# A change to a kernel

A Trainium2 kernel in Tile. Each change is traced through the code before it is run; then its result is given, and at the end why.

## The reference

~~~python
import jax, jax.numpy as jnp
from jax import lax
import numpy as np
D_MODEL = 1024
BATCH = 1
SEQ = 1024
DEPTH = 1
N_MEM = 256
D_MIX = D_MODEL
POOL_WIDTH = D_MIX // 2
POOL_WINDOWS = (2, 4, 8, 16)
POOL_GROUPS = len(POOL_WINDOWS)
POOL_GROUP_DIM = POOL_WIDTH // POOL_GROUPS
SGU_WIDTH = D_MIX - POOL_WIDTH
SGU_HEADS = 4
SGU_HEAD_DIM = SGU_WIDTH // SGU_HEADS
CHUNK = 128
D_IN_PROJ = POOL_WIDTH + 2 * SGU_WIDTH
XATTN_HEADS = 4
XATTN_HEAD_DIM = D_MODEL // XATTN_HEADS
D_FF = 2816
CONV_WIDTH = 3
EPS = 1e-6
kernel_name = "hybrid_pool_sgu_memxattn_convffn"
def rmsnorm(x, g):
    xf = x.astype(jnp.float32)
    y = xf * lax.rsqrt(jnp.mean(xf * xf, axis=-1, keepdims=True) + EPS)
    return (y * g.astype(jnp.float32)).astype(x.dtype)
def layernorm_nobias(x, g):
    xf = x.astype(jnp.float32)
    mu = jnp.mean(xf, axis=-1, keepdims=True)
    xc = xf - mu
    y = xc * lax.rsqrt(jnp.mean(xc * xc, axis=-1, keepdims=True) + EPS)
    return (y * g.astype(jnp.float32)).astype(x.dtype)
def pool_mixer(p, pool_w, pool_scale):
    B, S, _ = p.shape
    pf = p.astype(jnp.float32)
    c = jnp.pad(jnp.cumsum(pf, axis=1), ((0, 0), (1, 0), (0, 0)))
    t = jnp.arange(S)
    diffs = []
    for gi, win in enumerate(POOL_WINDOWS):
        sl = slice(gi * POOL_GROUP_DIM, (gi + 1) * POOL_GROUP_DIM)
        cg = c[..., sl]
        prev = jnp.pad(cg, ((0, 0), (win - 1, 0), (0, 0)))[:, :S]
        count = jnp.minimum(t + 1, win).astype(jnp.float32)[None, :, None]
        diffs.append((cg[:, 1:] - prev) / count - pf[..., sl])
    d = jnp.stack(diffs, axis=2).astype(p.dtype)
    y = jnp.einsum('bsgc,gcd->bsgd', d, pool_w).reshape(B, S, POOL_WIDTH)
    return y * pool_scale
def sgu_mixer(u, v, sgu_g, sgu_w, sgu_b):
    B, S, _ = u.shape
    vn = layernorm_nobias(v, sgu_g)
    vc = vn.reshape(B, S // CHUNK, CHUNK, SGU_HEADS, SGU_HEAD_DIM)
    mask = jnp.tril(jnp.ones((CHUNK, CHUNK), dtype=bool))
    w_masked = jnp.where(mask[None], sgu_w, jnp.zeros_like(sgu_w))
    z = jnp.einsum('hts,bnshd->bnthd', w_masked, vc) + sgu_b.T[:, :, None]
    return u * z.reshape(B, S, SGU_WIDTH)
def mem_cross_attention(xn, mem, mem_g, wq, wk, wv, wo):
    B, S, _ = xn.shape
    memn = rmsnorm(mem, mem_g)
    q = (xn @ wq).reshape(B, S, XATTN_HEADS, XATTN_HEAD_DIM)
    k = (memn @ wk).reshape(B, N_MEM, XATTN_HEADS, XATTN_HEAD_DIM)
    v = (memn @ wv).reshape(B, N_MEM, XATTN_HEADS, XATTN_HEAD_DIM)
    s = jnp.einsum('bshd,bmhd->bhsm', q, k).astype(jnp.float32) * (XATTN_HEAD_DIM ** -0.5)
    pr = jax.nn.softmax(s, axis=-1).astype(v.dtype)
    o = jnp.einsum('bhsm,bmhd->bshd', pr, v).reshape(B, S, D_MODEL)
    return o @ wo
def conv_ffn(xn, w_up, conv_w, conv_b, w_down):
    S = xn.shape[1]
    h = xn @ w_up
    hp = jnp.pad(h, ((0, 0), (CONV_WIDTH - 1, 0), (0, 0)))
    hc = conv_b + sum(conv_w[k] * hp[:, k:k + S] for k in range(CONV_WIDTH))
    gate, val = jnp.split(hc, 2, axis=-1)
    return (jax.nn.silu(gate) * val) @ w_down
def setup_inputs(seed: int = 0) -> dict:
    key = jax.random.key(seed)
    ks = jax.random.split(key, 24)
    f32 = jnp.float32
    n = lambda k, shape, s: (jax.random.normal(k, shape, f32) * s)
    gain = lambda k, shape: 1.0 + 0.05 * jax.random.normal(k, shape, f32)
    L = DEPTH
    return {
        "x": jax.random.normal(ks[0], (BATCH, SEQ, D_MODEL), f32),
        "mem": jax.random.normal(ks[1], (BATCH, N_MEM, D_MODEL), f32),
        "norm_mix_g": gain(ks[2], (L, D_MODEL)),
        "w_in": n(ks[3], (L, D_MODEL, D_IN_PROJ), D_MODEL ** -0.5),
        "pool_w": n(ks[4], (L, POOL_GROUPS, POOL_GROUP_DIM, POOL_GROUP_DIM), POOL_GROUP_DIM ** -0.5),
        "pool_scale": 1.0 + 0.1 * jax.random.normal(ks[5], (L, POOL_WIDTH), f32),
        "sgu_g": gain(ks[6], (L, SGU_WIDTH)),
        "sgu_w": n(ks[7], (L, SGU_HEADS, CHUNK, CHUNK), CHUNK ** -0.5),
        "sgu_b": 1.0 + 0.05 * jax.random.normal(ks[8], (L, SGU_HEADS, CHUNK), f32),
        "w_out": n(ks[9], (L, D_MIX, D_MODEL), D_MIX ** -0.5),
        "norm_xattn_g": gain(ks[10], (L, D_MODEL)),
        "mem_norm_g": gain(ks[11], (L, D_MODEL)),
        "wq": n(ks[12], (L, D_MODEL, D_MODEL), D_MODEL ** -0.5),
        "wk": n(ks[13], (L, D_MODEL, D_MODEL), D_MODEL ** -0.5),
        "wv": n(ks[14], (L, D_MODEL, D_MODEL), D_MODEL ** -0.5),
        "wo": n(ks[15], (L, D_MODEL, D_MODEL), D_MODEL ** -0.5),
        "norm_ffn_g": gain(ks[16], (L, D_MODEL)),
        "w_up": n(ks[17], (L, D_MODEL, 2 * D_FF), D_MODEL ** -0.5),
        "conv_w": n(ks[18], (L, CONV_WIDTH, 2 * D_FF), CONV_WIDTH ** -0.5),
        "conv_b": n(ks[19], (L, 2 * D_FF), 0.02),
        "w_down": n(ks[20], (L, D_FF, D_MODEL), D_FF ** -0.5),
        "final_norm_g": gain(ks[21], (D_MODEL,)),
    }
def reference(x, mem, norm_mix_g, w_in, pool_w, pool_scale, sgu_g, sgu_w, sgu_b, w_out,
              norm_xattn_g, mem_norm_g, wq, wk, wv, wo,
              norm_ffn_g, w_up, conv_w, conv_b, w_down, final_norm_g):
    h = x
    for l in range(DEPTH):
        xn = rmsnorm(h, norm_mix_g[l])
        proj = xn @ w_in[l]
        p = proj[..., :POOL_WIDTH]
        uv = jax.nn.gelu(proj[..., POOL_WIDTH:], approximate=False)
        u, v = uv[..., :SGU_WIDTH], uv[..., SGU_WIDTH:]
        y_pool = pool_mixer(p, pool_w[l], pool_scale[l])
        y_sgu = sgu_mixer(u, v, sgu_g[l], sgu_w[l], sgu_b[l])
        h = h + jnp.concatenate([y_pool, y_sgu], axis=-1) @ w_out[l]
        xn = rmsnorm(h, norm_xattn_g[l])
        h = h + mem_cross_attention(xn, mem, mem_norm_g[l], wq[l], wk[l], wv[l], wo[l])
        xn = rmsnorm(h, norm_ffn_g[l])
        h = h + conv_ffn(xn, w_up[l], conv_w[l], conv_b[l], w_down[l])
    return rmsnorm(h, final_norm_g)
_drawn_inputs = setup_inputs
def setup_inputs(seed=0):
    import zlib
    import numpy as np
    out = dict(_drawn_inputs(seed))
    spreads = {}
    factors = {'sgu_g': 4.086,
     'sgu_b': 3.144,
     'norm_xattn_g': 8.0,
     'mem_norm_g': 8.0,
     'conv_b': 27.457,
     'norm_ffn_g': 8.0}
    for name, (base, spread) in spreads.items():
        noise = np.random.default_rng([zlib.crc32(name.encode()), seed]).standard_normal(out[name].shape)
        drawn = base * np.exp(spread * noise) if base else spread * noise
        out[name] = __import__('jax').numpy.asarray(drawn.astype(out[name].dtype))
    for name, factor in factors.items():
        out[name] = (out[name] * factor).astype(out[name].dtype)
    return out
~~~

## The kernel

This version passes the check below. Lines that stand in the diff are not repeated here, as marked.

~~~python
from contextlib import ExitStack
import concourse.bass as bass
import concourse.tile as tile
from concourse import mybir
from concourse.masks import make_identity
from concourse._compat import with_exitstack
F32 = mybir.dt.float32
F32R = mybir.dt.float32r
AF = mybir.ActivationFunctionType
ALU = mybir.AluOpType
AX = mybir.AxisListType
ET = mybir.EngineType
P = 128
D = 1024
S = 1024
M = 256
NT = S // P
KT = D // P
DFF = 2816
NF = DFF // P
EPS = 1e-6
WINDOWS = (2, 4, 8, 16)
NPAR = 8 * 4 + 4 + 4 + 44 * 4
@with_exitstack
# ... lines 25 to 31 stand in the diff
    res = [pool.tile([P, D], F32, name=f"res{i}") for i in range(NT)]
    rawb = [pool.tile([P, 1024], F32, name=f"raw{i}") for i in range(2)]
    wb = [pool.tile([P, 1024], F32R, name=f"wb{i}") for i in range(4)]
    tb = [None] * 4
    ident = pool.tile([P, P], F32, name="ident")
    ones = pool.tile([P, P], F32, name="ones")
    par = pool.tile([P, NPAR], F32, name="par")
    small = pool.tile([P, 192], F32, name="small")
    keep = pool.tile([P, 32], F32, name="keep")
    mhalf = pool.tile([P, 1], F32, name="mhalf")
    inv = pool.tile([P, 16], F32, name="inv")
    def renew_half(i, h, dt):
        hslot[i, h] = pool.tile([P, 1024], dt, tag=f"h{i}_{h}", name=f"h{i}_{h}")
    def renew_temp(i, dt):
        tb[i] = pool.tile([P, 1024], dt, tag=f"tb{i}", name=f"tb{i}")
    def renew_misc(dt):
        return pool.tile([P, 1024], dt, tag="misc", name="misc")
    def half(i, h):
        if i < 12:
            return slot[i][:, h * 1024 : (h + 1) * 1024]
        return hslot[i, h]
    def quarter(s, k):
        return half(s, k % 4 // 2)[:, k % 2 * 512 : k % 2 * 512 + 512]
    for i in range(12, 16):
        for h in range(2):
            renew_half(i, h, F32)
    for i in range(4):
        renew_temp(i, F32)
    misc = renew_misc(F32R)
    def f32(ap):
        return ap.bitcast(F32)
    def big():
        return psum.tile([P, 1024], F32, tag="big", name="big")
    def sm():
        return psum.tile([P, 512], F32, tag="sm", name="sm", bufs=4)
    pg1, pgm, pg2, pg2s = (par[:, 8 * i : 8 * i + 8] for i in range(4))
    psg = par[:, 32:36]
    pps = par[:, 36:40]
    pconv = par[:, 40:216].rearrange("p (f c) -> p f c", c=4)
    nsmall = [0]
    def tiny(n=1):
        if nsmall[0] + n > 192:
            nsmall[0] = 0
        i = nsmall[0]
        nsmall[0] += n
        return small[:, i : i + n]
    raws = [list(rawb)]
    nraw = [0]
    def raw():
        r = raws[0][nraw[0] % len(raws[0])]
        nraw[0] += 1
        return r
    nw = [0]
    def wpair():
        i = nw[0] % 2
        nw[0] += 1
        return wb[2 * i], wb[2 * i + 1]
    nt = [0]
    trange = [[0, 1, 2, 3]]
    def temp():
# ... lines 92 to 103 stand in the diff
        if scale is None:
            nc.scalar.copy(hi, src)
            nc.vector.tensor_tensor(lo, src, f32(hi), ALU.subtract)
        else:
            nc.scalar.activation(hi, src, AF.Copy, scale=scale)
            nc.vector.scalar_tensor_tensor(lo, src, scale, f32(hi), ALU.mult, ALU.subtract)
    def load(dst, src):
        nc.sync.dma_start(dst, src)
    def rstd_row(src, r, junk=None):
        ss, v = tiny(), tiny()
        nc.scalar.activation(temp() if junk is None else junk, src, AF.Square, accum_out=ss)
# ... lines 115 to 131 stand in the diff
        return v(4 * t + k // 4), v(4 * t + 2 + k // 4)
    vw = lambda k: tuple(slot[s + k // 4].rearrange("p (k n) -> p k n", k=4)[:, k % 4] for s in (8, 10))
    raws[0] = [half(s, h) for s in (12, 13, 14, 15) for h in (0, 1)] + list(rawb)
    def xload(t, kp):
        r = raw().rearrange("p (k n) -> p k n", k=2)
        load(r, a["xT"][t, kp])
        return r
    def xsplit(t, kp, r):
        for j in range(2):
            k = 2 * kp + j
            hi, lo = xT(t, k)
            split(r[:, j], hi, lo, pg1[:, k : k + 1])
    def vsplit(kp, r):
        for j in range(2):
            hi, lo = vw(2 * kp + j)
            split(r[:, j], hi, lo)
    rx, rv = [], []
    for kp in range(4):
        rx.append(xload(0, kp))
        r = raw().rearrange("p (k n) -> p k n", k=2)
        load(r, a["w_v"][kp])
        rv.append(r)
    load(par[:, 24:NPAR], a["params"][:, 24:NPAR])
    for i in range(4):
        load(res[i], a["x"][i])
    rxb = [xload(1, 0), xload(1, 1)]
    for kp in range(4):
        xsplit(0, kp, rx[kp])
        vsplit(kp, rv[kp])
    rxb += [xload(1, 2), xload(1, 3)]
    for i in range(4, 8):
        load(res[i], a["x"][i])
    raws[0] = list(rawb)
    nraw[0] = 0
    vps = [sm() for _ in range(4)]
    for k in range(KT):
        wh, wl = vw(k)
        xh, xl = xT(0, k)
        for t in range(4):
            c = slice(t * P, (t + 1) * P)
            mm3(vps[t], xh[:, c], xl[:, c], wh, wl, k == 0, k == KT - 1)
    rstd1 = [rstd_row(res[i], keep[:, i : i + 1]) for i in range(4)]
    for kp in range(4):
        xsplit(1, kp, rxb[kp])
    rstd1 += [rstd_row(res[i], keep[:, i : i + 1]) for i in range(4, 8)]
    vn = [quarter(12 + i // 4, i) for i in range(8)]
    def v_norm(i, ps):
        nc.scalar.activation(vn[i], ps, AF.Gelu, scale=rstd1[i])
        st, mv, vr, rs = tiny(6), tiny(2), tiny(), tiny()
        nc.vector.bn_stats(st, vn[i])
        nc.vector.bn_aggr(mv, st)
        nc.vector.tensor_scalar(vr, mv[:, 1:2], EPS, None, ALU.add)
        nc.gpsimd.tensor_tensor(rs, vr, mhalf, ALU.pow)
        nc.vector.tensor_scalar(vn[i], vn[i], mv[:, 0:1], rs, ALU.subtract, ALU.mult)
    for i in range(4):
        v_norm(i, vps[i])
    sgw = half(14, 0)[:, 0:512].rearrange("p (h t) -> p h t", h=4)
    sgb = half(14, 0)[:, 512:1024]
    load(sgw, a["sgu_w"])
    load(sgb, a["sgu_b"].broadcast_to([P, 512]))
    nc.gpsimd.affine_select(
        out=sgw, in_=sgw, pattern=[[0, 4], [1, P]], compare_op=ALU.is_ge, fill=0.0, base=0, channel_multiplier=-1
    )
    for i in range(4, 8, 2):
        b = big()
        for j in range(2):
            c = slice((i + j - 4) * P, (i + j - 3) * P)
            for k in range(KT):
                xh, xl = xT(1, k)
# ... lines 201 to 216 stand in the diff
        s = 12 if c >= 2 else 14
        return half(s, c % 2), half(s + 1, c % 2)
    def in_proj(m):
        wh, wl = stream(a["w_pu"][m], 8)
        b = big()
        for t in range(2):
            for k in range(KT):
# ... lines 224 to 231 stand in the diff
        z = temp()
        for q in range(2):
            zp = sm()
            for j in range(4):
                c = 4 * q + j
                mm(zp[:, j * P : (j + 1) * P], vn[c][:, h * P : (h + 1) * P], sgw[:, h], True, True)
            nc.vector.scalar_tensor_tensor(
                z[:, q * 512 : (q + 1) * 512].rearrange("p (c t) -> p c t", c=4),
                zp.rearrange("p (c t) -> p c t", c=4),
                psg[:, h : h + 1],
                sgb[:, h * P : (h + 1) * P].rearrange("p (o t) -> p o t", o=1).broadcast_to([P, 4, P]),
                ALU.mult,
                ALU.add,
            )
        nc.vector.tensor_tensor(z, z, u, ALU.mult)
        split(z, *yT(4 + h))
    plw = misc.rearrange("p (s g d) -> p s g d", s=2, g=4)
    r = raw()
    load(r[:, :512], a["pool_w"])
    split(r[:, :512], misc[:, :512], misc[:, 512:])
    def window(g, b):
        win = WINDOWS[g]
        p = tb[1]
        nc.vector.tensor_tensor(p, b, R, ALU.mult)
        src, w, n = p, 1, 0
        bufs = yT(g)
        while w < win:
            dst = bufs[n % 2]
            nc.gpsimd.tensor_copy(dst[:, :w], src[:, :w])
            nc.vector.tensor_tensor(dst[:, w:], src[:, w:], src[:, : S - w], ALU.add)
            src, w, n = dst, 2 * w, n + 1
        e = win - 1
        nc.vector.tensor_tensor(src[:, :e], src[:, :e], inv[:, :e], ALU.mult)
        nc.vector.tensor_tensor(src[:, :e], src[:, :e], p[:, :e], ALU.subtract)
        nc.vector.scalar_tensor_tensor(src[:, e:], src[:, e:], 1.0 / win, p[:, e:], ALU.mult, ALU.subtract)
        split(src, tb[2], tb[3])
    def pool_out(g):
        s = 12 if g >= 2 else 14
        renew_half(s, g % 2, F32R)
        renew_half(s + 1, g % 2, F32R)
        b = big()
        for t in range(2):
            c = slice(t * 512, (t + 1) * 512)
            mm3(b[:, c], plw[:, 0, g], plw[:, 1, g], tb[2][:, c], tb[3][:, c], True, True)
        split(b, *yT(g), pps[:, g : g + 1])
    def wo_at(n, c):
        i = (c + 4) % 8
        v = lambda s: slot[s].rearrange("p (k n) -> p k n", k=4)[:, i % 4]
        return v(4 * n + i // 4), v(4 * n + 2 + i // 4)
    def wo_load(n, kp):
        r = raw()
        load(r.rearrange("p (k n) -> p k n", k=2), a["w_out"][n, kp])
        i = (2 * kp + 4) % 8
        split(r, half(4 * n + i // 4, (i % 4) // 2), half(4 * n + 2 + i // 4, (i % 4) // 2))
    renew_temp(2, F32R)
    renew_temp(3, F32R)
    pending = None
    for g in (3, 2, 1, 0):
        b = in_proj(4 + (3 - g))
        if g == 0:
            for kp in (2, 3, 0, 1):
                wo_load(0, kp)
        if pending is not None:
            pool_out(pending)
        window(g, b)
        pending = g
    def add_res(i, n, ps):
        r = res[i][:, n * 512 : (n + 1) * 512]
        nc.vector.tensor_tensor(r, r, ps, ALU.add)
    def mix_out(ps, n, i, cs, start, stop):
        c_ = slice(i * P, (i + 1) * P)
        for c in cs:
            yh, yl = yT(c)
            wh, wl = wo_at(n, c)
            mm3(ps, yh[:, c_], yl[:, c_], wh, wl, start and c == cs[0], stop and c == cs[-1])
    sgu_c, pool_c = (4, 5, 6, 7), (3, 2, 1, 0)
    first = [sm() for _ in range(4)]
    for i in range(4):
        mix_out(first[i], 0, i, sgu_c, True, False)
    pool_out(0)
    renew_temp(2, F32)
    renew_temp(3, F32)
    misc = renew_misc(F32)
    trange[0] = [0, 1, 2, 3]
    for i in range(4):
        mix_out(first[i], 0, i, pool_c, False, True)
        add_res(i, 0, first[i])
    for kp in (2, 3, 0, 1):
        wo_load(1, kp)
    for i in range(4, 8):
        ps = sm()
        mix_out(ps, 0, i, sgu_c + pool_c, True, True)
        add_res(i, 0, ps)
    memT = [slot[s].rearrange("p (k m) -> p k m", k=8) for s in (0, 1)]
    kT = [slot[s].rearrange("p (k m) -> p k m", k=8) for s in (2, 3)]
    vT = [slot[s].rearrange("p (k m) -> p k m", k=8) for s in (4, 5)]
    Rm = misc[:, :256]
    def mem_prepare():
        for q in range(2):
            r = raw().rearrange("p (k m) -> p k m", k=4)
            load(r, a["memT"][:, 4 * q : 4 * q + 4])
# ... lines 333 to 345 stand in the diff
    rstd2 = []
    for i in range(8):
        ps = sm()
# ... lines 349 to 358 stand in the diff
            for j in range(2):
                wh, wl = stream(w[2 * q + j], 8)
                for k in range(KT):
                    mm3(b[:, j * M : (j + 1) * M], wh[:, k], wl[:, k], memT[0][:, k], memT[1][:, k], k == 0, k == KT - 1)
            t = temp()[:, :512]
            nc.vector.tensor_tensor(
                t.rearrange("p (j m) -> p j m", j=2),
                b.rearrange("p (j m) -> p j m", j=2),
                Rm.rearrange("p (o m) -> p o m", o=1).broadcast_to([P, 2, M]),
                ALU.mult,
            )
            t = t.rearrange("p (j m) -> p j m", j=2)
# ... lines 371 to 387 stand in the diff
        for q in range(2):
            b = sm()
            for j in range(4):
                k = 4 * q + j
                transpose(b[:, j * P : (j + 1) * P], src[:, k * P : (k + 1) * P])
            b = b.rearrange("p (k t) -> p k t", k=4)
            split(b, hi[:, 4 * q : 4 * q + 4], lo[:, 4 * q : 4 * q + 4])
    x2 = {}
    def x2_turn(i):
        t = temp()
        nc.vector.tensor_scalar(t, res[i], rstd2[i], None, ALU.mult)
# ... lines 399 to 404 stand in the diff
        xh, xl = x2.pop(i)
        for n in range(2):
            c = slice(n * 512, (n + 1) * 512)
            for k in range(KT):
                ah, al = Aw(k)
                mm3(b[:, c], xh[:, k], xl[:, k], ah[:, c], al[:, c], k == 0, k == KT - 1)
        nm, sums, rc = tiny(4), tiny(4), tiny(4)
        nc.vector.tensor_reduce(nm, b.rearrange("p (h m) -> p h m", h=4), AX.X, ALU.max, negate=True)
        p = temp()
        for h in range(4):
            c = slice(h * M, (h + 1) * M)
            nc.scalar.activation(p[:, c], b[:, c], AF.Exp, bias=nm[:, h : h + 1], accum_out=sums[:, h : h + 1])
        nc.vector.reciprocal(rc, sums)
        p3 = p.rearrange("p (h m) -> p h m", h=4)
        nc.vector.tensor_tensor(
            p3, p3, rc.rearrange("p (h o) -> p h o", o=1).broadcast_to([P, 4, M]), ALU.mult
        )
# ... lines 422 to 428 stand in the diff
        if i + 2 < 8:
            x2_turn(i + 2)
        if 1 <= i < 7:
            p_turn(i - 1)
    def B_at(n, hm):
        if n == 0:
            s = (10, 11) if hm < 4 else (12, 13)
        else:
# ... lines 437 to 443 stand in the diff
            for j in range(2):
                mm3(b, vT[0][:, 2 * h + j, c], vT[1][:, 2 * h + j, c], wh[:, j], wl[:, j], j == 0, j == 1)
            split(b, *B_at(n, 2 * h + mt))
    B_head(0, 0)
    p_turn(6)
    B_head(0, 1)
    B_head(0, 2)
    p_turn(7)
    B_head(0, 3)
    def attn_out(n, i):
        b = sm()
        ph, pl = PT(i)
        for hm in range(8):
            bh, bl = B_at(n, hm)
            mm3(b, ph[:, hm], pl[:, hm], bh, bl, hm == 0, hm == 7)
        add_res(i, n, b)
    for i in range(8):
        if i == 7:
            B_head(1, 0)
            B_head(1, 1)
# ... lines 464 to 476 stand in the diff
        r = rstd_row(res[i], keep[:, i : i + 1], t)
        nc.vector.scalar_tensor_tensor(t, res[i], r, g3, ALU.mult, ALU.mult)
        xs[i] = t
    def x3_turn(i):
        src = xs.pop(i)
        c = slice((i % 4) * P, (i % 4 + 1) * P)
        for q in range(2):
            b = sm()
            for j in range(4):
# ... lines 486 to 575 stand in the diff
    col = lambda v: np.asarray(v).reshape(-1, P).T
    w_in, conv_w, conv_b = (np.asarray(v)[0] for v in (w_in, conv_w, conv_b))
    x, mem = np.asarray(x)[0], np.asarray(mem)[0]
    cols = lambda w: w.reshape(8, P, -1, P).transpose(2, 1, 0, 3)
    w_p = cols(w_in[:, :512])
    conv = np.stack([conv_w[0], conv_w[1], conv_w[2], conv_b], axis=-1)
    g2 = col(norm_xattn_g[0])
    return {
        "params": np.concatenate(
            [col(norm_mix_g[0]), col(mem_norm_g[0]), g2, g2, col(sgu_g[0]), col(pool_scale[0]),
             conv.reshape(44, P, 4).transpose(1, 0, 2).reshape(P, 176)], axis=1),
        "x": x.reshape(8, P, D),
        "xT": x.T.reshape(4, 2, P, 2, 512).transpose(3, 0, 2, 1, 4),
        "w_v": w_in[:, 1024:].reshape(4, 2, P, 512).transpose(0, 2, 1, 3),
        "w_pu": np.concatenate([cols(w_in[:, 512:1024]), w_p[::-1]], axis=0),
        "pool_w": np.asarray(pool_w)[0].transpose(1, 0, 2).reshape(P, 512),
        "sgu_w": np.asarray(sgu_w)[0].transpose(2, 0, 1),
        "sgu_b": np.asarray(sgu_b)[0].reshape(1, 512),
        "w_out": np.asarray(w_out)[0].reshape(4, 2, P, 2, 512).transpose(3, 0, 2, 1, 4),
        "memT": mem.T.reshape(8, P, M).transpose(1, 0, 2),
        "mem": mem.reshape(2, P, D),
        "wk": cols(np.asarray(wk)[0]),
        "wv": cols(np.asarray(wv)[0]),
        "wqT": cols(np.asarray(wq)[0].T),
        "wo": np.asarray(wo)[0].reshape(4, 2, P, 2, 512).transpose(3, 0, 2, 1, 4),
        "g3": np.asarray(norm_ffn_g)[0].reshape(1, D),
        "w_up": cols(np.asarray(w_up)[0]),
        "w_down": np.asarray(w_down)[0].reshape(NF, P, D),
        "gF": np.asarray(final_norm_g).reshape(1, D),
    }
def kernel(**inputs):
    import numpy as _np
    import concourse.bacc as _bacc
    import concourse.tile as _tile
    from concourse.bass_utils import run_bass_kernel_spmd as _run
    nc = _bacc.Bacc("TRN2", target_bir_lowering=False, num_devices=1)
    arrays, aps = {}, {}
    for name, v in _layout(**inputs).items():
        v = _np.ascontiguousarray(v)
        arrays[f"in_{name}_dram"] = v
        aps[name] = nc.dram_tensor(f"in_{name}_dram", v.shape, mybir.dt.from_np(v.dtype), kind="ExternalInput").ap()
    out = nc.dram_tensor("out_0_dram", (S, D), F32, kind="ExternalOutput").ap()
    with _tile.TileContext(nc) as tc:
        kernel_body(tc, aps, out)
    r = _run(nc, [arrays], core_ids=[0])
    return r.results[0]["out_0_dram"].reshape(1, S, D)
~~~

## The check

Each version is built for the chip and then run in the instruction-level simulator with its race detector on. The run must end, and the outputs must be finite and agree with the reference within bounds. A version can fail by a data race, a semaphore race, a deadlock, NaN or inf, wrong values, a read of memory that it has not written, or a refusal by the build. The simulator fills memory that was never written with NaN and refuses most reads of bytes that still belong to an earlier tile. Tile gives a tile its slot at its first write; tiles of one tag take their slots in the order in which the code first writes them, while other ready work may be reordered; a deadlock over slots is found when the kernel is built.

## Change 1, to the kernel above

~~~diff
--- before.py
+++ after.py
@@ -25,7 +25,10 @@
 def kernel_body(ctx: ExitStack, tc: tile.TileContext, a, out: bass.AP):
     nc = tc.nc
     pool = ctx.enter_context(tc.tile_pool(name="sb", bufs=1))
-    psum = ctx.enter_context(tc.tile_pool(name="ps", bufs=2, space=bass.MemoryType.PSUM))
+    ps_attn = ExitStack()
+    psum = ps_attn.enter_context(
+        tc.tile_pool(name="ps", bufs=2, space=bass.MemoryType.PSUM, reuse_waits="tile")
+    )
     ctx.enter_context(tc.manual_schedule(engines={ET.PE, ET.SP}))
     slot = [pool.tile([P, 2048], F32R, name=f"slot{i}") for i in range(12)]
     hslot = {}
@@ -92,12 +95,12 @@
         t = tb[trange[0][nt[0] % len(trange[0])]]
         nt[0] += 1
         return t
-    def mm(o, l, r, start, stop):
-        i = nc.tensor.matmul(o, l, r, start=start, stop=stop)
-    def mm3(o, lh, ll, rh, rl, start, stop):
-        mm(o, lh, rh, start, False)
-        mm(o, lh, rl, False, False)
-        mm(o, ll, rh, False, stop)
+    def mm(o, l, r, start, stop, more=False):
+        i = nc.tensor.matmul(o, l, r, start=start, stop=stop, skip_group_check=more)
+    def mm3(o, lh, ll, rh, rl, start, stop, more=False):
+        mm(o, lh, rh, start, False, more)
+        mm(o, lh, rl, False, False, more)
+        mm(o, ll, rh, False, stop, more)
     def transpose(o, i_):
         i = nc.tensor.transpose(o, i_, ident)
     def split(src, hi, lo, scale=None):
@@ -115,17 +118,24 @@
         nc.vector.tensor_scalar(v, ss, 1.0 / D, EPS, ALU.mult, ALU.add)
         nc.gpsimd.tensor_tensor(r, v, mhalf, ALU.pow)
         return r
-    def stream(src_ap, k):
+    def stream(src_ap, k, parts=1):
         r = raw()
         load(r.rearrange("p (k n) -> p k n", k=k), src_ap)
         hi, lo = wpair()
-        split(r, hi, lo)
+        with tc.high_priority():
+            for q in range(parts):
+                c = slice(q * 1024 // parts, (q + 1) * 1024 // parts)
+                split(r[:, c], hi[:, c], lo[:, c])
         return (hi.rearrange("p (k n) -> p k n", k=k), lo.rearrange("p (k n) -> p k n", k=k))
     nc.vector.memset(mhalf, -0.5)
     for i in range(15):
         nc.gpsimd.memset(inv[:, i : i + 1], 1.0 / (i + 1))
     nc.gpsimd.memset(ones, 1.0)
     make_identity(nc, ident)
+    warm = sm()
+    for _ in range(8):
+        mm(warm[:, :P], ones, ones, True, True)
+    nc.scalar.copy(tb[0][:, :1], ones[:, :1])
     load(par[:, 0:24], a["params"][:, 0:24])
     def xT(t, k):
         v = lambda s: slot[s].rearrange("p (k n) -> p k n", k=4)[:, k % 4]
@@ -201,16 +211,6 @@
                 mm3(b[:, j * 512 : (j + 1) * 512], xh[:, c], xl[:, c], *vw(k), k == 0, k == KT - 1)
         for j in range(2):
             v_norm(i + j, b[:, j * 512 : (j + 1) * 512])
-    R = tb[0]
-    trange[0] = [1, 2, 3]
-    for h in range(2):
-        b = sm()
-        for j in range(4):
-            i = 4 * h + j
-            d = temp()[:, :P]
-            nc.vector.tensor_scalar(d, ident, rstd1[i], None, ALU.mult)
-            mm(b[:, j * P : (j + 1) * P], ones, d, True, True)
-        nc.vector.tensor_copy(R[:, h * 512 : (h + 1) * 512], b)
     def yT(c):
         if c >= 4:
             return half(8 + (c - 4) // 2, c % 2), half(10 + (c - 4) // 2, c % 2)
@@ -224,8 +224,19 @@
                 xh, xl = xT(t, k)
                 mm3(b[:, t * 512 : (t + 1) * 512], wh[:, k], wl[:, k], xh, xl, k == 0, k == KT - 1)
         return b
+    trange[0] = [1, 2, 3]
     for h in range(4):
         b = in_proj(h)
+        if h == 0:
+            R, dg = tb[0], temp()
+            for q in range(2):
+                rp = sm()
+                for j in range(4):
+                    i = 4 * q + j
+                    d = dg[:, i * P : (i + 1) * P]
+                    nc.vector.tensor_scalar(d, ident, rstd1[i], None, ALU.mult)
+                    mm(rp[:, j * P : (j + 1) * P], ones, d, True, True)
+                nc.vector.tensor_copy(R[:, q * 512 : (q + 1) * 512], rp)
         u = temp()
         nc.vector.tensor_tensor(u, b, R, ALU.mult)
         nc.scalar.activation(u, u, AF.Gelu)
@@ -333,13 +344,15 @@
             for j in range(4):
                 k = 4 * q + j
                 split(r[:, j], memT[0][:, k], memT[1][:, k], pgm[:, k : k + 1])
-        b = sm()
         for q in range(2):
             r = raw()
             load(r, a["mem"][q])
-            rs = rstd_row(r, keep[:, 8 + q : 9 + q])
+            rstd_row(r, keep[:, 8 + q : 9 + q])
+    def mem_row():
+        b = sm()
+        for q in range(2):
             d = temp()[:, :P]
-            nc.vector.tensor_scalar(d, ident, rs, None, ALU.mult)
+            nc.vector.tensor_scalar(d, ident, keep[:, 8 + q : 9 + q], None, ALU.mult)
             mm(b[:, q * P : (q + 1) * P], ones, d, True, True)
         nc.vector.tensor_copy(Rm, b[:, :256])
     nc.vector.tensor_scalar(pg2s, pg2, 1.0 / 16, None, ALU.mult)
@@ -349,10 +362,13 @@
         mix_out(ps, 1, i, sgu_c + pool_c, True, True)
         add_res(i, 1, ps)
         rstd2.append(rstd_row(res[i], keep[:, 16 + i : 17 + i]))
+        if i == 1:
+            mem_prepare()
         if i == 6:
-            mem_prepare()
-    raws[0] = list(rawb)
+            mem_row()
+    raws[0] = rawb + [tb[2], tb[3]]
     nraw[0] = 0
+    trange[0] = [0, 1]
     def mem_proj(w, dst):
         for q in range(4):
             b = sm()
@@ -371,17 +387,6 @@
             split(t, dst[0][:, 2 * q : 2 * q + 2], dst[1][:, 2 * q : 2 * q + 2])
     mem_proj(a["wk"], kT)
     mem_proj(a["wv"], vT)
-    Aw = lambda dt: (half(8 + dt // 2, dt % 2), half(12 + dt // 2, dt % 2))
-    for dt in range(KT):
-        wh, wl = stream(a["wqT"][dt], 8)
-        b = big()
-        for h in range(4):
-            for j in range(2):
-                k = 2 * h + j
-                mm3(b[:, h * M : (h + 1) * M], wh[:, k], wl[:, k], kT[0][:, k], kT[1][:, k], j == 0, j == 1)
-        split(b, *Aw(dt), pg2s[:, dt : dt + 1])
-    raws[0] = list(rawb)
-    nraw[0] = 0
     pt_slots = ((6, 7), (0, 1), (2, 3), (8, 9))
     PT = lambda i: tuple(half(s, i % 2).rearrange("p (k t) -> p k t", k=8) for s in pt_slots[i // 2])
     def turn(src, hi, lo):
@@ -399,6 +404,22 @@
         hi, lo = wpair()
         x2[i] = tuple(w.rearrange("p (k t) -> p k t", k=8) for w in (hi, lo))
         turn(t, *x2[i])
+    def streams_done():
+        x2_turn(0)
+        raws[0] = list(rawb)
+        nraw[0] = 0
+        trange[0] = [0, 1, 2, 3]
+    Aw = lambda dt: (half(8 + dt // 2, dt % 2), half(12 + dt // 2, dt % 2))
+    for dt in range(KT):
+        if dt == KT - 1:
+            streams_done()
+        wh, wl = stream(a["wqT"][dt], 8)
+        b = big()
+        for h in range(4):
+            for j in range(2):
+                k = 2 * h + j
+                mm3(b[:, h * M : (h + 1) * M], wh[:, k], wl[:, k], kT[0][:, k], kT[1][:, k], j == 0, j == 1)
+        split(b, *Aw(dt), pg2s[:, dt : dt + 1])
     pr = {}
     def scores(i):
         b = big()
@@ -422,7 +443,7 @@
         pr[i] = p
     def p_turn(i):
         turn(pr.pop(i), *PT(i))
-    x2_turn(0)
+    nw[0] += 1
     x2_turn(1)
     for i in range(8):
         scores(i)
@@ -437,7 +458,7 @@
             s = (14, 15) if hm < 4 else (12, 13)
         return tuple(quarter(x, hm) for x in s)
     def B_head(n, h):
-        wh, wl = stream(a["wo"][n, h], 2)
+        wh, wl = stream(a["wo"][n, h], 2, 2)
         for mt in range(2):
             b = sm()
             c = slice(mt * P, (mt + 1) * P)
@@ -464,13 +485,15 @@
         attn_out(0, i)
     B_head(1, 2)
     B_head(1, 3)
-    x3_slots = (((4, 5), (10, 11)), ((6, 7), (0, 1)))
-    def x3(t, k):
+    blk = {"B11": (4, 10), "B21": (5, 11), "B12": (0, 1), "B22": (6, 7),
+           "T1": (2, 3), "T2": (8, 9), "T3": (12, 13), "T4": (14, 1)}
+    def xb(name, k):
         return tuple(
-            slot[x3_slots[t][s][k // 4]].rearrange("p (k n) -> p k n", k=4)[:, k % 4] for s in range(2)
+            quarter(s, k) if s >= 12 else slot[s].rearrange("p (k n) -> p k n", k=4)[:, k] for s in blk[name]
         )
     g3 = misc
     load(g3, a["g3"].broadcast_to([P, D]))
+    trange[0] = [0, 1, 2]
     xs = {}
     def norm3(i):
         t = temp()
@@ -486,90 +509,296 @@
                 k = 4 * q + j
                 transpose(b[:, j * P : (j + 1) * P], src[:, k * P : (k + 1) * P])
             hi, lo = (
-                slot[x3_slots[i // 4][s][q]].rearrange("p (k n) -> p k n", k=4)[:, :, c] for s in range(2)
+                slot[s].rearrange("p (k n) -> p k n", k=4)[:, :, c] for s in blk[f"B{q + 1}{i // 4 + 1}"]
             )
             split(b.rearrange("p (k t) -> p k t", k=4), hi, lo)
     for i in range(8):
         attn_out(1, i)
-        norm3(i)
         if i >= 2:
             x3_turn(i - 2)
-    def up(b, w, t):
-        for k in range(KT):
-            xh, xl = x3(t, k)
-            mm3(b[:, t * 512 : (t + 1) * 512], w[0][:, k], w[1][:, k], xh, xl, k == 0, k == KT - 1)
-    def conv(b, f):
-        c = lambda j: pconv[:, f, j : j + 1]
-        t = temp()
-        nc.scalar.activation(t, b, AF.Identity, bias=c(3), scale=c(2))
-        nc.vector.scalar_tensor_tensor(t[:, 1:], b[:, : S - 1], c(1), t[:, 1:], ALU.mult, ALU.add)
-        nc.vector.scalar_tensor_tensor(t[:, 2:], b[:, : S - 2], c(0), t[:, 2:], ALU.mult, ALU.add)
-        return t
-    act = lambda f: tuple(half(s + 2 * (f // 2 % 2), f % 2) for s in (12, 13))
-    wd_slots = ((2, 3), (8, 9))
-    wd = lambda f: tuple(half(s, f % 2) for s in wd_slots[f // 2 % 2])
-    def glu(gb, vb, f):
-        tg = conv(gb, f)
-        nc.scalar.activation(tg, tg, AF.Silu)
-        tv = conv(vb, NF + f)
-        nc.vector.tensor_tensor(tg, tg, tv, ALU.mult)
-        split(tg, *act(f))
-    def wd_load(f):
-        r = raw()
-        load(r, a["w_down"][f])
-        split(r, *wd(f))
-    def down(i, n, fs):
-        b = sm()
-        down_part(b, i, n, fs, True, True)
-        add_res(i, n, b)
-    def down_part(b, i, n, fs, start, stop):
-        c, cn = slice(i * P, (i + 1) * P), slice(n * 512, (n + 1) * 512)
-        for f in fs:
-            ah, al = act(f)
-            wh, wl = wd(f)
-            mm3(b, ah[:, c], al[:, c], wh[:, cn], wl[:, cn], start and f == fs[0], stop and f == fs[-1])
-    gF = misc
-    for f in range(NF):
-        wg = stream(a["w_up"][f], 8)
-        wv_ = stream(a["w_up"][NF + f], 8)
-        gb, vb = big(), big()
-        if f == 0:
-            up(gb, wg, 0)
-            x3_turn(6)
-            up(vb, wv_, 0)
-            x3_turn(7)
-            up(gb, wg, 1)
-            up(vb, wv_, 1)
-            load(gF, a["gF"].broadcast_to([P, D]))
+        norm3(i)
+    NC = NF // 2
+    ring = [rawb[0][:, :512], rawb[0][:, 512:], rawb[1][:, :512], rawb[1][:, 512:], misc[:, :512]]
+    rA11, rA21, rA22, rA12, rS1 = ring
+    wd_raw = misc[:, 512:]
+    ps_attn.close()
+    psum = ctx.enter_context(
+        tc.tile_pool(name="ps2", bufs=4, space=bass.MemoryType.PSUM, reuse_waits="tile")
+    )
+    bank = [psum.tile([P, 512], F32, tag=f"bank{q}", name=f"bank{q}", bufs=1) for q in range(4)]
+    sg = [[tb[f][:, t * 512 : (t + 1) * 512] for t in range(2)] for f in range(2)]
+    tvs = [tb[2][:, t * 512 : (t + 1) * 512] for t in range(2)]
+    ntv = [0]
+    def hl(t):
+        return t[:, :512], t[:, 512:]
+    def blk4(ap):
+        return ap.rearrange("p (k f) -> p k f", k=4)
+    def load_pair(kind, c):
+        f0, f1 = (kind * NF + 2 * c + j for j in range(2))
+        load(blk4(rA11), a["w_up"][f0, :, 0:4])
+        load(blk4(rA21), a["w_up"][f1, :, 0:4])
+        load(blk4(rA22), a["w_up"][f1, :, 4:8])
+        load(blk4(rA12), a["w_up"][f0, :, 4:8])
+    def product(o, w, name, start=True, stop=True, more=False):
+        wh, wl = (blk4(x) for x in hl(w))
+        for k in range(4):
+            xh, xl = xb(name, k)
+            mm3(o, wh[:, k], wl[:, k], xh, xl, start and k == 0, stop and k == 3, more)
+    edge = {}
+    def conv(src, f, t, kind, j):
+        c = lambda q: pconv[:, f, q : q + 1]
+        o = tvs[ntv[0] % 2]
+        ntv[0] += 1
+        stt = nc.vector.scalar_tensor_tensor
+        nc.scalar.activation(o, src, AF.Identity, bias=c(3), scale=c(2))
+        stt(o[:, 1:], src[:, :511], c(1), o[:, 1:], ALU.mult, ALU.add)
+        stt(o[:, 2:], src[:, :510], c(0), o[:, 2:], ALU.mult, ALU.add)
+        if t == 0:
+            edge[kind, j] = tiny(2)
+            nc.vector.tensor_copy(edge[kind, j], src[:, 510:512])
         else:
-            up(gb, wg, 0)
-            up(gb, wg, 1)
-            up(vb, wv_, 0)
-            up(vb, wv_, 1)
-        wd_load(f)
-        glu(gb, vb, f)
-        if f % 2 == 1 and 3 <= f < NF - 1:
-            for i in range(8):
-                for n in range(2):
-                    down(i, n, (f - 3, f - 2))
-    def final(i):
-        o = temp()
-        r = rstd_row(res[i], keep[:, 16 + i : 17 + i], o)
-        nc.vector.scalar_tensor_tensor(o, res[i], r, gF, ALU.mult, ALU.mult)
-        nc.sync.dma_start(out[i * P : (i + 1) * P, :], o)
-    last = (NF - 4, NF - 3, NF - 2, NF - 1)
-    bs = [sm() for _ in range(4)]
-    for j in range(4):
-        down_part(bs[j], j // 2, j % 2, last[:2], True, False)
-    for j in range(4):
-        down_part(bs[j], j // 2, j % 2, last[2:], False, True)
-        add_res(j // 2, j % 2, bs[j])
-        if j % 2:
-            final(j // 2)
-    for i in range(2, 8):
+            e = edge.pop((kind, j))
+            stt(o[:, 0:2], e, c(0), o[:, 0:2], ALU.mult, ALU.add)
+            stt(o[:, 0:1], e[:, 1:2], c(1), o[:, 0:1], ALU.mult, ALU.add)
+        if kind == 0:
+            nc.scalar.activation(sg[j][t], o, AF.Silu)
+        else:
+            nc.vector.tensor_tensor(sg[j][t], sg[j][t], o, ALU.mult)
+    def act_at(c, j, t, lo_tiles=None):
+        q = 2 * j + t
+        if c == NC - 1:
+            return (slot[4][:, q * 512 : (q + 1) * 512], slot[10][:, q * 512 : (q + 1) * 512])
+        return slot[0][:, q * 512 : (q + 1) * 512], half(15, j)[:, t * 512 : (t + 1) * 512]
+    def act_split(c, j, t):
+        split(sg[j][t], *act_at(c, j, t))
+    wdp = {}
+    nwd = [0]
+    def wd_load(c, q):
+        load(wd_raw, a["w_down"][2 * c + q % 2, :, q // 2 * 512 : (q // 2 + 1) * 512])
+    def wd_split(c, q):
+        if c == NC - 1:
+            wdp[c, q] = tuple(slot[s][:, q * 512 : (q + 1) * 512] for s in (5, 11))
+        else:
+            wdp[c, q] = hl((wb[2], wb[3], tb[3])[nwd[0] % 3])
+            nwd[0] += 1
+        split(wd_raw, *wdp[c, q])
+    todo = []
+    ready = {}
+    nprep = [0]
+    def prepare():
+        if nprep[0] >= len(todo):
+            return
+        kind, c, q = todo[nprep[0]]
+        w = wb[nprep[0] % 2]
+        ready[kind, c, q] = w
+        nprep[0] += 1
+        sub = lambda o, x, y: nc.vector.tensor_tensor(o, x, y, ALU.subtract)
+        with tc.high_priority():
+            if q == 0:
+                load_pair(kind, c)
+            split((rA11, rA12, rA11, rA21, rS1, rA22, rA12)[q], *hl(w))
+            if q == 0:
+                nc.vector.tensor_tensor(rS1, rA21, rA22, ALU.add)
+                sub(rA21, rA11, rA21)
+                sub(rA11, rS1, rA11)
+            if q == 1:
+                sub(rA12, rA12, rA11)
+    def pair(kind, c, X, Z, Y, V, between=None):
+        f0, f1 = (kind * NF + 2 * c + j for j in range(2))
+        name = "G" if kind == 0 else "V"
+        if kind == 0:
+            c11, c21, c22 = sg[0][0], sg[1][0], sg[1][1]
+        else:
+            renew_half(15, 0, F32)
+            renew_half(15, 1, F32)
+            c11, c21, c22 = half(15, 0)[:, :512], half(15, 1)[:, :512], half(15, 1)[:, 512:]
+        add = lambda o, x: nc.vector.tensor_tensor(o, o, x, ALU.add)
+        def go(q, o, xname, start=True, stop=True):
+            product(o, ready.pop((kind, c, q)), xname, start, stop, not start)
+            prepare()
+        def finish(j, t):
+            if kind == 1:
+                act_split(c, j, t)
+        go(0, X, "B11", True, True)
+        nc.scalar.copy(c11, X)
+        go(1, Z, "B21")
+        add(c11, Z)
+        conv(c11, f0, 0, kind, 0)
+        if kind == 1:
+            renew_half(15, 0, F32R)
+        finish(0, 0)
+        go(2, X, "T2", False)
+        nc.scalar.copy(c21, X)
+        go(3, Y, "T3")
+        go(4, X, "T1", False)
+        nc.scalar.copy(c22, X)
+        add(c22, Y)
+        add(c21, Y)
+        go(5, V, "T4")
+        add(c21, V)
+        conv(c21, f1, 0, kind, 1)
+        conv(c22, f1, 1, kind, 1)
+        if kind == 1:
+            renew_half(15, 1, F32R)
+        finish(1, 0)
+        finish(1, 1)
+        go(6, X, "B22", False)
+        conv(X, f0, 1, kind, 0)
+        finish(0, 1)
+    def down_part(b, c, i, q, start, stop):
+        j, cols = q % 2, slice(i % 4 * P, (i % 4 + 1) * P)
+        ah, al = act_at(c, j, i // 4)
+        wh, wl = wdp[c, q]
+        mm3(b, ah[:, cols], al[:, cols], wh, wl, start, stop)
+    def add_high(i, n, b):
+        with tc.high_priority():
+            add_res(i, n, b)
+    def down(c):
+        bs = {}
+        def part(i, n, j):
+            if j == 0:
+                bs[i] = sm()
+            down_part(bs[i], c, i, 2 * n + j, j == 0, j == 1)
+            if j == 1:
+                add_high(i, n, bs.pop(i))
+        for i in range(6):
+            part(i, 0, 0)
+            part(i, 0, 1)
+        part(6, 0, 0)
+        part(7, 0, 0)
+        with tc.high_priority():
+            wd_split(c, 3)
+        part(6, 0, 1)
+        part(7, 0, 1)
+        part(0, 1, 0)
+        part(1, 1, 0)
+        part(0, 1, 1)
+        part(1, 1, 1)
+        for i in range(2, 8):
+            part(i, 1, 0)
+            part(i, 1, 1)
+    for c in range(NC):
+        for kind in range(2):
+            if c:
+                todo += [(kind, c, q) for q in range(7)]
+    tt = nc.vector.tensor_tensor
+    def combine(h):
+        c = slice(h * 256, (h + 1) * 256)
+        for k in range(4):
+            (b11h, b11l), (b12h, b12l), (b22h, b22l) = (
+                tuple(f32(x)[:, c] for x in xb(n, k)) for n in ("B11", "B12", "B22")
+            )
+            u, t1, t2, t3 = (tb[3][:, q * 256 : (q + 1) * 256] for q in range(4))
+            tt(u, b12h, b12l, ALU.add)
+            tt(t1, u, b11h, ALU.subtract)
+            tt(t1, t1, b11l, ALU.subtract)
+            tt(t2, b22h, t1, ALU.subtract)
+            tt(t2, t2, b22l, ALU.add)
+            split(t2, *(x[:, c] for x in xb("T2", k)))
+            tt(t3, b22h, u, ALU.subtract)
+            tt(t3, t3, b22l, ALU.add)
+            split(t3, *(x[:, c] for x in xb("T3", k)))
+            split(t1, *(x[:, c] for x in xb("T1", k)))
+    wA11, wA12, wA21, wA22 = wb
+    def plain(o, t, wa, wc):
+        product(o, wa, f"B1{t + 1}", True, False)
+        product(o, wc, f"B2{t + 1}", False)
+    def load_plain(kind):
+        load_pair(kind, 0)
+        for r, w in ((rA11, wA11), (rA12, wA12), (rA21, wA21), (rA22, wA22)):
+            split(r, *hl(w))
+    load_plain(0)
+    plain(bank[0], 0, wA11, wA12)
+    combine(0)
+    with tc.high_priority():
+        x3_turn(6)
+        x3_turn(7)
+    plain(bank[1], 0, wA21, wA22)
+    plain(bank[2], 1, wA11, wA12)
+    plain(bank[3], 1, wA21, wA22)
+    with tc.high_priority():
+        load_plain(1)
+    val = [sm() for _ in range(4)]
+    plain(val[2], 1, wA11, wA12)
+    plain(val[3], 1, wA21, wA22)
+    plain(val[0], 0, wA11, wA12)
+    plain(val[1], 0, wA21, wA22)
+    prepare()
+    prepare()
+    combine(1)
+    for b, f, t in ((0, 0, 0), (2, 0, 1), (1, 1, 0), (3, 1, 1)):
+        conv(bank[b], f, t, 0, f)
+    conv(val[0], NF, 0, 1, 0)
+    act_split(0, 0, 0)
+    conv(val[1], NF + 1, 0, 1, 1)
+    act_split(0, 1, 0)
+    for k in range(4):
+        (b21h, b21l), (t2h, t2l) = (tuple(f32(x) for x in xb(n, k)) for n in ("B21", "T2"))
+        t4 = tb[3][:, k % 2 * 512 : k % 2 * 512 + 512]
+        nc.gpsimd.tensor_tensor(t4, b21h, t2h, ALU.subtract)
+        nc.gpsimd.tensor_tensor(t4, t4, t2l, ALU.subtract)
+        nc.gpsimd.tensor_tensor(t4, t4, b21l, ALU.add)
+        split(t4, *xb("T4", k))
+    renew_temp(3, F32R)
+    for f in range(2):
+        conv(val[2 + f], NF + f, 1, 1, f)
+        act_split(0, f, 1)
+    rot = 0
+    for c in range(NC):
+        if c:
+            pair(0, c, *(bank[(rot + q) % 4] for q in range(4)))
+            rot += 1
+            down(c - 1)
+        for q in range(3 if c < NC - 1 else 0):
+            wd_load(c, q)
+            wd_split(c, q)
+        if c < NC - 1:
+            wd_load(c, 3)
+        if c:
+            with tc.high_priority() if c == NC - 1 else ExitStack():
+                pair(1, c, *(bank[(rot + q) % 4] for q in range(4)))
+            rot += 1
+    for q in range(4):
+        wd_load(NC - 1, q)
+        wd_split(NC - 1, q)
+    gF = rawb[0]
+    load(gF, a["gF"].broadcast_to([P, D]))
+    outs = [tb[0], tb[1], tb[2], rawb[1]]
+    sums = {}
+    def final(i, n):
+        c = slice(n * 512, (n + 1) * 512)
+        o, ss = outs[i % 4], tiny()
+        nc.scalar.activation(o[:, c], res[i][:, c], AF.Square, accum_out=ss)
+        if n == 0:
+            sums[i] = tiny()
+            nc.vector.tensor_scalar(sums[i], ss, D * EPS, None, ALU.add)
+            return
+        v, r = tiny(), tiny()
+        nc.vector.tensor_scalar(v, ss, sums.pop(i), 1.0 / D, ALU.add, ALU.mult)
+        nc.gpsimd.tensor_tensor(r, v, mhalf, ALU.pow)
+        for q in range(2):
+            c = slice(q * 512, (q + 1) * 512)
+            nc.vector.scalar_tensor_tensor(o[:, c], res[i][:, c], r, gF[:, c], ALU.mult, ALU.mult)
+            nc.sync.dma_start(out[i * P : (i + 1) * P, c], o[:, c])
+    c = NC - 1
+    bs = [sm() for _ in range(4)] + [bank[(rot + q) % 4] for q in range(4)]
+    for q in range(7):
+        down_part(bs[q], c, q // 2, 2 * (q % 2), True, False)
+    for i in range(8):
         for n in range(2):
-            down(i, n, last)
-        final(i)
+            if i < 4:
+                b = bs[2 * i + n]
+            else:
+                b = sm()
+            if i > 3 or (i, n) == (3, 1):
+                down_part(b, c, i, 2 * n, True, False)
+            down_part(b, c, i, 2 * n + 1, False, True)
+            add_high(i, n, b)
+            if i < 4:
+                final(i, n)
+            else:
+                with tc.high_priority():
+                    final(i, n)
 def _layout(x, mem, norm_mix_g, w_in, pool_w, pool_scale, sgu_g, sgu_w, sgu_b, w_out, norm_xattn_g, mem_norm_g,
             wq, wk, wv, wo, norm_ffn_g, w_up, conv_w, conv_b, w_down, final_norm_g):
     import numpy as np
~~~

### Trace

1. Hunks in order.
 - `psum` moves to its own stack `ps_attn`, with `reuse_waits="tile"`.
 - `mm`/`mm3` gain `more`, passed as `skip_group_check`.
 - `stream` splits in `parts` under high priority.
 - A `warm` matmul and a one-column ACT copy are added.
 - The `R` build moves into `h == 0`.
 - `mem_prepare` is cut in two, with `mem_row` later.
 - `raws` gains `tb[2], tb[3]`; `trange` narrows to `[0, 1]`.
 - The `Aw` loop moves after `x2_turn`; `streams_done` and `nw[0] += 1` are added.
 - `B_head` uses two parts.
 - `x3_slots` becomes `blk`.
 - The FFN is rewritten: a seven-product scheme, pool `ps2`, `bank0..3`, a weight ring, renewed halves 15, and a new tail.

2. PSUM space. The first pool holds `big` 2 x 2 banks plus `sm` 4 = 8. After `ps_attn.close()`, `ps2` holds `bank0..3` at `bufs=1` (4) plus `sm` 4 = 8. `sm()` reads the enclosing name `psum`, which is rebound, so later calls land in `ps2`. `big()` is not called again. What `reuse_waits` does cannot be seen in the printed lines.

3. Early additions. `warm` reads `ones`, written by `nc.gpsimd.memset(ones, 1.0)` just above; nobody reads `warm`. `R` is assigned before its first read `tensor_tensor(u, b, R, ...)` at h=0. `dg` is a whole 1024-column temp and i runs 0..7, filling eight 128-column diagonals from `rstd1`. `window` comes later and sees the same `R`. Closed.

4. `mem_prepare` at i == 1 writes slots 0,1. Are these still w_out? `wo_at(0, c)` uses slots 0..3, and its last reader is `mix_out(ps, 0, 7, ...)`, earlier in the code; n=1 reads 4..7. `keep[:, 8:10]` is written there and read by `mem_row` at i == 6; `rstd2` sits at 16+i. Disjoint.

5. Do the weight pairs collide with `x2`? `x2_turn(0)` inside `streams_done` takes pair p, the last wqT stream takes 1-p, `nw[0] += 1` skips p, `x2_turn(1)` takes 1-p, and `x2_turn(2)` takes p after `scores(0)` has popped it. The last stream is finished by the PE before `x2_turn(1)`. The temps are `[0, 1]` while `tb[2..3]` serve as raw, and both lists are restored together.

6. `blk` against the attention data. Turns 0..3 write slots 4,5,10,11: vT was last read in `B_head(1, 3)`, and B(0) in `attn_out(0, 7)`. Turns 4,5 write 0,1,6,7, at i=6 and 7, when PT(0..3) have been read. T1 (2,3) and T2 (8,9) are PT(4..7), read by `attn_out(1, 7)`; T3 and T4's high part are in 12..14, which are F32R since `pool_out`. T4's low part shares slot 1 with B12's: T4 is written after `combine(1)`, and `pair` never names B12. `act_at` puts activations in slot 0 (B12 high), first written after `combine(1)` too. The renamed slots hold up.

7. `xs` live on three temps: `x3_turn(i-2)` now precedes `norm3(i)`, so two are live. Turns 6 and 7 read theirs later, after `load_plain(0)` and `combine(0)`; `combine` uses only `tb[3]`, outside `trange [0, 1, 2]`. The first write to `sg`/`tvs` is the conv of `bank[0]`, after both turns. `combine(0)` reads B12 columns 0:256, turns 4 and 5, already written.

8. The algebra. In `prepare`, q=0: S1 = A21+A22, rA21 = A11-A21 = S3, rA11 = S1-A11 = S2; q=1: rA12 = A12-S2 = S4. Right sides: T1 = B12-B11, T2 = B22-T1, T3 = B22-B12, T4 = B21-T2. Then X = A11B11, c11 = X + A12B21. X += S2T2; c21 = X. Y = S3T3. X += S1T1; c22 = X + Y. c21 += Y + A22(B21-T2), where the textbook's subtraction is absorbed in T4's sign. X += S4B22 gives (f0, t1). Each matches A·B; `conv` gets f0/t0, f1/t0, f1/t1, f0/t1 in that order.

9. Accumulation in X spans `go(0)`, `go(2)`, `go(4)`, `go(6)`. Only go(0) starts; by the Trainium skill's PSUM page a first-matmul clear covers one bank, and Z, Y, V are other banks, so X's bits stay set. `nc.scalar.copy(c11, X)` reads between: the page allows a synchronised read in mid group, and Tile orders go(2)'s write behind it, same tile. The group check is skipped by `more = not start`. GpSimd never touches PSUM: the T4 chain reads SBUF.

10. Conv edges. At t=0, `tiny(2)` keeps src columns 510,511. At t=1, o[0:2] += e·c0, o[0] += e[1]·c1: h(-2), h(-1) correctly. Within each pair t=0 precedes t=1 for j=0 (c11, X) and j=1 (c21, c22). `Silu` writes `sg[0][0]` after all reads of c11, which is the same storage. Each PSUM-reading vector op has a single PSUM tensor.

11. Weight ring. Index n uses `wb[n % 2]`; two are prepared at start, and go(n) prepares n+2 into the pair just read. Item q=0 of the next pair is prepared after go(5); item 6 (S4) was split after go(4), so `load_pair` overwrites nothing unsplit. The `todo` order matches pair(0,c), pair(1,c) for c=1..10: 140 items.

12. Down weights. Cycle wb[2], wb[3], tb[3]; at c=0: q0→wb2, q1→wb3, q2→tb3, q3→wb2. q3 always lands on q0's buffer, and `wd_split(c, 3)` follows all eight parts of q=0. At c=1: q0→wb3, after `down(0)`. `wd_raw` keeps q3 until that split; no other `wd_load` intervenes. `tb[3]` is renewed F32R after T4's last split.

13. Half 15 slots. At pair(1,c) `renew_half(15, 0, F32)` is first written by the copy to c11, needing the old activation tile's readers, `down(c-1)`, earlier on the PE. The F32R tile is first written by `finish(0, 0)` after conv(c11). Could the SP queue block this? `wd_load(c, 3)` waits on `wd_split(c, 2)`, which waits on down(c-1); the next `load_pair` follows it. No cycle. At c=10 activations go to slots 4,10, B11, read only by go(0); the renewed F32R tiles stay unused.

14. Tail. wd of c=10 goes to slots 5,11 after go(1) of the last pair. Eight outputs use four `sm` and four banks; X of the last pair is `bank[(rot+3)%4]`, that is bs[7], started only at (3,1). `final`: (ss1 + ss0 + D·EPS)/D = mean + EPS. `gF` and `outs[3]` reuse `rawb` after the last split.

15. The riskiest access is X's reopened accumulation with reads between; `more` and the one-bank clear close it. The remaining doubt is the pool handover and the options whose behaviour is not printed. No fault was found; the forecast is a pass.

Verdict before the run: it passes the check (chance of passing: 80 in 100).

### Result

The version passed the check.

## Why change 1 passed

A near version gave wrong values:

~~~text
output 0 (1, 1024, 1024): relative error 4.942e-01 (under 2e-2 is asked for); farthest at (0, 36, 679): -3.6021621227264404 for 2.7186832427978516
~~~

From that version to this one:

~~~diff
--- before.py
+++ after.py
@@ -444,4 +444,5 @@
     def p_turn(i):
         turn(pr.pop(i), *PT(i))
+    nw[0] += 1
     x2_turn(1)
     for i in range(8):
~~~

The code decides it: `wpair` hands out `wb` pairs in strict alternation by `nw[0] % 2`, and the four `wb` tiles are never renewed, so a second owner is ordered only behind uses already written in the code.

The change puts `x2_turn(0)` inside `streams_done`, ahead of the last `wqT` stream. Call the pair of `x2[0]` p; that stream takes 1-p. `nw[0] += 1` steps over p, so `x2_turn(1)` takes 1-p, whose matmuls stand earlier in the loop. `x2_turn(2)` takes p after `scores(0)` has read it.

Without the line `x2_turn(1)` takes p and overwrites `x2[0]` before `scores(0)`. The read is ordered and finite but holds the turned tokens of block 1. After that the rotation is sound again: `x2_turn(2)` takes 1-p and `scores(1)` reads its own data. So tokens 0 to 127 get the wrong attention, and the convolution carries it two rows further.

The message fits: relative error 4.942e-01, farthest at token 36, inside block 0, with no NaN or race. Before the change `x2_turn(0)` and `x2_turn(1)` stood next to each other, with no stream between, so plain alternation sufficed.

On a chip. No chip run of this version is shown, and a pass in the simulator leaves that open.

The trace in hindsight. The forecast was right. Step 5 decided it: it ran the alternation through the last stream, the skip and `scores(0)`, which is what the near version's run confirms. Step 15 named the reopened accumulation in X as the riskiest access; steps 8 and 9 had closed that from the code and the PSUM page. Step 2 left open what `reuse_waits` does at the handover to `ps2`, and step 15 carried that doubt; the pass settles it for the simulator only. The recounts of steps 11, 12 and 14 (140 items, q3 on q0's buffer, `bs[7]` as the last X) agree with the code.

To carry over. When a call that takes a buffer from an alternating counter is moved across another taker, recount the counter from that call to the last read of its buffer; ordered reuse of one tile raises no race and gives finite wrong values.
